# A change to a kernel

A Trainium2 kernel in raw Bass. Each change is traced through the code before it is run; then its result is given, and at the end why.

## The inputs

From the reference program:

~~~python
D_MODEL = 1024
BATCH = 1
SEQ = 512
DEPTH = 2
N_EVEN = (DEPTH + 1) // 2
N_ODD = DEPTH // 2
GDN_HEAD_DIM = 128
GDN_WIDTH = D_MODEL // 2
GDN_HEADS = GDN_WIDTH // GDN_HEAD_DIM
CONV_K = 4
CHUNK = 64
S5_WIDTH = D_MODEL - GDN_WIDTH
S5_GROUP = 16
S5_GROUPS = S5_WIDTH // S5_GROUP
S5_STATE = 64
SB_HEAD_DIM = 128
SB_HEADS = D_MODEL // SB_HEAD_DIM
QBLOCK = 128
FFN_HIDDEN = -(-8 * D_MODEL // (3 * 256)) * 256
EVEN_IN = 4 * GDN_WIDTH + 2 * GDN_HEADS + S5_WIDTH
NORM_EPS = 1e-6
kernel_name = "hybrid_gdn_s5_stickbreak_adaln"
~~~

The reference program's inputs, by name, type and shape:

~~~text
x: float32 [1, 512, 1024]
c: float32 [1, 1024]
ada_w: float32 [2, 1024, 6144]
ada_b: float32 [2, 6144]
norm_mix_w: float32 [2, 1024]
norm_ffn_w: float32 [2, 1024]
ffn_w_in: float32 [2, 1024, 5632]
ffn_w_out: float32 [2, 2816, 1024]
hy_w_in: float32 [1, 1024, 2568]
hy_conv_w: float32 [1, 4, 1536]
hy_a_log: float32 [1, 4]
hy_dt_bias: float32 [1, 4]
hy_head_norm_w: float32 [1, 128]
s5_lam_re: float32 [1, 32, 64]
s5_lam_im: float32 [1, 32, 64]
s5_log_dt: float32 [1, 32]
s5_b_re: float32 [1, 32, 64, 16]
s5_b_im: float32 [1, 32, 64, 16]
s5_c_re: float32 [1, 32, 16, 64]
s5_c_im: float32 [1, 32, 16, 64]
s5_d: float32 [1, 512]
s5_glu_w: float32 [1, 512, 512]
s5_glu_b: float32 [1, 512]
hy_w_out: float32 [1, 1024, 1024]
sb_w_in: float32 [1, 1024, 3072]
sb_w_out: float32 [1, 1024, 1024]
final_norm_w: float32 [1024]
~~~

## The kernel

This version passes the check below. Parts that the changes do not touch are left out, as marked.

~~~python
from contextlib import ExitStack
import numpy as np
import concourse.bass as bass
from concourse import mybir
F32 = mybir.dt.float32
F32R = mybir.dt.float32r
I32 = mybir.dt.int32
ALU = mybir.AluOpType
ACT = mybir.ActivationFunctionType
AX = mybir.AxisListType
P = 128
T = 512
D = 1024
KT = D // P
TT = T // P
# ... lines 16 to 20 left out
G, GH, GP = 32, 16, 64
PAIRS = G // 2
SC = 8
# ... lines 24 to 26 left out
B_U, B_QKV, B_Z, B_GLU, B_OUT0, B_FF0 = 0, 4, 16, 20, 24, 32
FF_UNITS = 2 * (HALVES[0] + HALVES[1]) + 2 * 16
B_SB = B_FF0 + FF_UNITS
# ... lines 30 to 50 left out
def trunk(nc, x, c, ada_w, ada_b, norm_mix_w, norm_ffn_w, ffn_w_in, ffn_w_out, hy_w_in, hy_conv_w,
# ... lines 52 to 55 left out
    with ctx:
        base = -(-nc.sbuf_base // 64) * 64
        def at(name, offset, shape, dt=F32):
            return nc.alloc_sbuf_tensor_at(name, shape, dt, offset=base + round(offset * KB))
        h = at("h", 0, [P, KT, T])
        raw = [at(f"raw{s}", 16 + 8 * s, [P, 2048]) for s in range(2)]
        whi = [at(f"whi{s}", 32 + 8 * s, [P, 2048], F32R) for s in range(2)]
        wlo = [at(f"wlo{s}", 48 + 8 * s, [P, 2048], F32R) for s in range(2)]
        hn_hi = at("hn_hi", 64, [P, KT, T], F32R)
        hn_lo = at("hn_lo", 80, [P, KT, T], F32R)
# ... lines 66 to 68 left out
        ada1_acc = at("ada1_acc", 168, [P, 3072])
        x_tok = at("x_tok", 64, [P, TT, D])
        x_sq = at("x_sq", 154, [P, TT, D])
# ... lines 72 to 78 stand in the diff
        bb_re, bb_im = (at(n, 117 + i, [P, PAIRS, GH]) for i, n in enumerate(("bb_re", "bb_im")))
        w_ba = at("w_ba", 119, [P, KT, 8])
        w_ba_hi, w_ba_lo = at("w_ba_hi", 119.25, [P, KT, 8], F32R), at("w_ba_lo", 119.5, [P, KT, 8], F32R)
        u_perm = at("u_perm", 96, [P, 4, SC, NC])
        v_re = at("v_re", 120, [P, PAIRS, SC + 1, GH])
        v_im = at("v_im", 129, [P, PAIRS, SC + 1, GH])
        m_in = at("m_in", 138, [P, G, P])
        u_rows = at("u_rows", 154, [P, G, NC])
        m_pair, u_pair = (t[:, :, :].rearrange("p (i two) m -> p i two m", two=2) for t in (m_in, u_rows))
        wt_re = at("wt_re", 178, [P, PAIRS, SC, GH])
# ... lines 89 to 95 stand in the diff
                        for i, n in enumerate(("pw_re", "pw_im")))
        f_co = at("f_co", 177.375, [P, 2, PAIRS])
        y_s5 = at("y_s5", 162, [P, 4, SC, NC])
# ... lines 99 to 127 left out
        ident, ones, triu, tril, below = (small(n, [P, P])
# ... lines 129 to 131 left out
        tmp = [small(f"tmp{i}", [P, T]) for i in range(2)]
        S = at("S", 194.5, [P, NH, P])
# ... lines 134 to 137 left out
        vec_a, vec_b = at("vec_a", 174.0, [96, P]), at("vec_b", 174.5, [93, P])
        ba_row = at("ba_row", 136, [8, T])
        vb = small("vb", [P, 93])
        ada_bias = small("ada_bias", [P, 96])
        mod = small("mod", [P, 96])
        c_col, c_act = small("c_col", [P, 8]), small("c_act", [P, 8])
        n_scale = small("n_scale", [P, KT])
        cst = small("cst", [P, 2])
        ss, rstd = small("ss", [P, TT]), small("rstd", [P, TT])
        ba = small("ba", [P, TT, 8])
# ... lines 148 to 155 left out
        lam = at("lam", 184, [P, 12, PAIRS])
        q_pw = at("q_pw", 200.5, [P, 2, SC, PAIRS])
        g_tq = at("g_tq", 176.0, [P, 4, PAIRS])
        bb_t = at("bb_t", 175.0, [P, PAIRS, GH])
        both_re, both_im = at("both_re", 112, [P, PAIRS, 48]), at("both_im", 115, [P, PAIRS, 48])
# ... lines 161 to 167 stand in the diff
        flat = banks[:, :, :].rearrange("p b t -> p (b t)")
        u_dram = nc.dram_tensor("u_rows_dram", [SC, W, NC], F32, kind="Internal").ap()
        y_dram = nc.dram_tensor("y_rows_dram", [SC, W, NC], F32, kind="Internal").ap()
        def sem(name):
            return ctx.enter_context(nc.semaphore(name))
        raw_in = [sem(f"raw{s}_loaded") for s in range(2)]
        hi_done, lo_done = sem("weights_hi_done"), sem("weights_lo_done")
        block_done, block_free = sem("block_done"), sem("block_free")
        x_in, vec_in, c_in, lam_in, bc_in, gdn_in = (sem(n) for n in (
# ... lines 177 to 179 left out
        vec_t, vec_ready, c_ready = sem("vectors_turned"), sem("vectors_ready"), sem("c_ready")
        x_t, x_done = sem("x_turned"), sem("x_copied")
        xn_tok, xn_t, xn_done = sem("x_normed"), sem("x_normed_turned"), sem("x_normed_copied")
        ada0_ld = [sem(f"ada0_loaded{s}") for s in range(2)]
        first_ld = [sem(f"ada_first{g}_loaded") for g in range(8)]
        ba_rows, ba_copied = sem("ba_rows_summed"), sem("ba_rows_copied")
        ada1_ld = [sem(f"ada1_loaded{s}") for s in range(2)]
        both_done = sem("both_groups_ready")
        sq_zero, shift_sum = sem("square_sums_zeroed"), sem("shift_columns_summed")
        ada_used, mod_sum, mod_done = sem("ada_tiles_used"), sem("mod_summed"), sem("mod_ready")
        sq_done, sq_added, ss_done = sem("squares_ready"), sem("squares_added"), sem("mean_square_ready")
        sd_done, diag_done, rb_done = sem("norm_root_ready"), sem("norm_diag_ready"), sem("norm_rows_ready")
        h_scaled, hi_norm, hn_done = sem("h_scaled"), sem("hn_hi_done"), sem("hn_done")
        dve_step, act_step, pool_step = sem("dve_steps"), sem("act_steps"), sem("pool_steps")
        dt_done, lam_exp, lam_trig = (sem(n) for n in ("dt_ready", "lambda_angles", "lambda_trig"))
        lam_t, pw_done, c_t, c_done, bb_done, v_done, wt_done, wt_t_done, w_done = (sem(n) for n in (
            "powers_turned", "powers_ready", "c_turned", "c_ready_s5", "b_bar_ready", "v_ready",
            "w_rows_ready", "w_turned", "w_ready"))
        m_zero, k_sum, k_done, m_done = (sem(n) for n in (
            "m_zeroed", "taps_summed", "taps_ready", "m_ready"))
        u_out, u_in, p_sum, p_done, scan_done = (sem(n) for n in (
# ... lines 201 to 206 left out
        ba_in, ba_split, ba_sum = (sem(n) for n in (
# ... lines 208 to 232 left out
        g_abs, g_ln, beta_done, o_red, oz_done, glu_hi = (sem(n) for n in (
# ... lines 234 to 260 left out
        def _(sp):
            def load_slot(n, s, views, first=False):
                if not first:
                    sp.wait_ge(lo_done, n - 1)
                for dst, src in views:
                    sp.dma_start(dst, src).then_inc(raw_in[s], 16)
            def cols(wt, col, k=KT, width=256):
                def views(s):
                    half = k // 2
                    dst = raw[s][:, 0:k * width].rearrange("p (k m) -> p k m", k=k)
                    src = wt[:, bass.ds(col, width)].rearrange("(k p) m -> p k m", p=P)
                    return [(dst[:, 0:half, :], src[:, 0:half, :]), (dst[:, half:k, :], src[:, half:k, :])]
                return views
            def ada0_tile(part, t):
                n = 8 * part + t
                if n >= 18:
                    sp.wait_ge(ada_used, n - 1)
                src = ada_w[0].rearrange("(p t) n -> p t n", t=8)[:, t, part * D:(part + 1) * D]
                sp.dma_start(ada0_in[n % 2][:, :], src).then_inc(ada0_ld[n % 2], 16)
# ... lines 280 to 284 left out
            for g in range(8):
# ... lines 286 to 288 left out
                if g == 3:
                    load_slot(0, 0, cols(w, U0)(0), first=True)
            load_slot(1, 1, cols(w, U0 + 256)(1), first=True)
            for s in range(2):
                load_slot(2 + s, s, cols(w, 256 * s)(s))
            sp.wait_ge(hn_done, KT)
            sp.dma_start(skip[:, :, :].rearrange("p g h -> p (g h)"), s5_d.to_broadcast([GH, W]))\
              .then_inc(skip_in, 16)
            for t in range(4):
# ... lines 298 to 308 stand in the diff
                ada0_tile(2, t)
                if t % 4 == 3:
                    load_slot(8 + t // 4, t // 4, cols(w, 256 * (6 + t // 4))(t // 4))
            for t in range(2):
                ada0_tile(3, t)
            sp.wait_ge(k_done, 8)
            sp.wait_ge(skip_done, 1)
            for j in range(1, SC):
                sp.dma_start(m_in[j * GH:(j + 1) * GH, :, j * GH:P],
                             m_in[0:GH, :, 0:P - j * GH]).then_inc(m_done, 16)
# ... lines 319 to 325 left out
            for i in range(SC):
# ... lines 327 to 329 left out
                sp.dma_start(y_dram[i].rearrange("(g h) c -> h g c", h=GH),
                             u_rows[i * GH:(i + 1) * GH, :, :]).then_inc(y_out, 16)
# ... lines 332 to 338 left out
            def ffn(layer, slot):
                first = 0
                for half, n_f in enumerate(HALVES):
                    def in_slots(i):
                        for s in range(2):
                            sp.wait_ge(lo_done, slot + 2 * i + s - 1)
                            dst = raw[s][:, :].rearrange("p (k two m) -> p k two m", k=KT, two=2)
                            for two in range(2):
                                src = ffn_w_in[layer][:, bass.ds(two * F + (first + s) * P + i * 256, P)]
                                sp.dma_start(dst[:, :, two, :], src.rearrange("(k p) m -> p k m", p=P))\
                                  .then_inc(raw_in[s], 16)
# ... lines 350 to 382 left out
        def _(pe):
# ... lines 384 to 387 left out
            def gemm(b, s, j, rhs_hi, rhs_lo, k_tiles=KT, width=256, units=1, last_tile=None):
                mh = whi[s][:, 0:k_tiles * width].rearrange("p (k m) -> p k m", k=k_tiles)
                ml = wlo[s][:, 0:k_tiles * width].rearrange("p (k m) -> p k m", k=k_tiles)
                c0, c1 = j * P, (j + 1) * P
                for k in range(k_tiles):
                    if last_tile is not None and k == k_tiles - 1:
                        pe.wait_ge(block_free, last_tile)
                    last = pass3(bank[b][:, :], mh[:, k, c0:c1], ml[:, k, c0:c1],
                                 rhs_hi[:, k, :], rhs_lo[:, k, :], k == 0, k == k_tiles - 1)
                last.then_inc(block_done, units)
            def slot_ready(n):
                pe.wait_ge(lo_done, n + 1)
            def four_blocks(slot, unit, rhs_hi, rhs_lo, k_tiles=KT, first=False):
                for s in range(2):
                    slot_ready(slot + s)
                    for j in range(2):
                        r = 2 * s + j
                        if not first:
                            pe.wait_ge(block_free, unit + r - 3)
                        gemm(r, s, j, rhs_hi, rhs_lo, k_tiles)
# ... lines 408 to 420 left out
            def norm(n, mods=()):
# ... lines 422 to 432 left out
                if mods:
                    pe.wait_ge(ada_used, 64)
# ... lines 435 to 440 left out
                if mods:
                    last.then_inc(mod_sum, 1)
            def mod_parts(part, accs, n_used, b=7):
                for n, acc in enumerate(accs):
                    pe.wait_ge(ada_used, n_used[n])
# ... lines 446 to 449 left out
                last.then_inc(mod_sum, 1)
# ... lines 451 to 455 left out
            def shift_tile(t):
                pe.wait_ge(first_ld[t // 2], 16)
                if t == 0:
                    pe.wait_ge(c_ready, 1)
                    pe.wait_ge(sq_zero, 1)
                    pe.matmul(bank[4][:, 0:KT], ones[:, :], sq_sum[:, 0:KT], start=True, stop=False)
                for k in range(KT):
                    last = pe.matmul(bank[4][:, k:k + 1], ada_first[t // 4][:, t % 4, k * P:(k + 1) * P],
                                     c_act[:, t:t + 1], start=False, stop=t == 7 and k == KT - 1)
                if t == 7:
                    last.then_inc(shift_sum, 1)
            pe.wait_ge(x_in, 16 * TT)
            for k in range(KT):
                if k >= 4:
                    pe.wait_ge(x_done, k - 3)
                for t in range(TT):
                    last = pe.transpose(bank[k % 4][:, t * P:(t + 1) * P], x_tok[:, t, k * P:(k + 1) * P],
# ... lines 473 to 486 stand in the diff
                if k >= 4:
                    pe.wait_ge(xn_done, k - 3)
                for t in range(TT):
# ... lines 490 to 495 stand in the diff
            as_tiles_come(0, B_U, 0, (0, 1), lambda w_: w_[:, :].rearrange("p (k two m) -> p k two m", k=KT, two=2))
            pe.wait_ge(lam_exp, 1)
            pe.wait_ge(ba_split, 2)
            for k in range(KT):
                last = pass3(bank[5][0:8, :], w_ba_hi[:, k, :], w_ba_lo[:, k, :], hn_hi[:, k, :],
                             hn_lo[:, k, :], k == 0, k == KT - 1)
            last.then_inc(ba_rows, 1)
            slot_ready(1)
            for j in range(2):
                gemm(2 + j, 1, j, hn_hi, hn_lo)
            pe.wait_ge(c_raw_in, 16 * 4)
            for part, b in enumerate((4, 6)):
# ... lines 508 to 529 stand in the diff
                    b = 4 + 2 * part + hb
                    for r in range(8):
                        for par in range(2):
                            i = 8 * hb + r
                            last = pe.matmul(bank[b][64 * par:64 * par + 64, r * NC:(r + 1) * NC],
                                             w_in[2 * part + hb][:, r, 64 * par:64 * par + 64],
                                             u_rows[:, 2 * i + par, :], start=True, stop=True)
                    last.then_inc(p_sum, 1)
            def squares_summed(w_, heads):
                for hd in heads:
                    pe.wait_ge(qk_sq, NH * w_ + hd + 1)
                    for c_ in range(TT):
                        last = pe.matmul(bank[6 - w_][:, TT * hd + c_:TT * hd + c_ + 1],
# ... lines 543 to 564 stand in the diff
                pe.wait_ge(g_abs, 1)
                pe.wait_ge(both_done, 1)
                pe.wait_ge(p_done, 4)
                pe.wait_ge(block_free, B_QKV + 6)
                for r in range(4):
                    for q, b in enumerate(TAP_BANKS):
                        pe.matmul(bank[b][0:48, r * P:(r + 1) * P], both_re[:, 4 * q + r, :],
                                  v_re[:, 4 * q + r, 0:SC, :], start=True, stop=False)
# ... lines 573 to 580 left out
                gl = g_log[:, :, :].rearrange("p c h -> p (c h)")
                pe.matmul(bank[7][:, 340:356], triu[:, :], gl, start=True, stop=True)
                pe.matmul(bank[7][:, 356:372], ones[:, :], gl, start=True, stop=True).then_inc(gc_sum, 1)
# ... lines 584 to 590 stand in the diff
            pe.wait_ge(gc_diff, 1)
            blocks_then(8, B_Z, {0: lambda: squares_summed(1, (2, 3)),
                                 1: lambda: mod_parts(2, ada0_acc, (24, 32))})
# ... lines 594 to 606 left out
            pe.wait_ge(mod_done, 2)
# ... lines 608 to 621 left out
            pe.wait_ge(m_done, 16 * (SC - 1))
# ... lines 623 to 760 left out
            def ffn(layer, slot, unit, n):
                for half, n_f in enumerate(HALVES):
# ... lines 763 to 784 left out
                    slot, unit = slot + n_f, unit + 2 * n_f
# ... lines 786 to 804 left out
                    slot, unit = slot + 8, unit + 16
# ... lines 806 to 808 left out
            def project(p_, m):
                kind, j = m // 2, m % 2
                s, unit = (p_ + kind) % 2, B_SB + 6 * p_ + m
# ... lines 812 to 942 left out
        def _(act):
            count = [0]
            def step(ins):
                count[0] += 1
                ins.then_inc(act_step, 1)
                act.wait_ge(act_step, count[0])
# ... lines 949 to 959 left out
            act.dma_start(vec_a[:, :], ada_b.rearrange("l (k p) -> (l k) p", p=P)).then_inc(vec_in, 16)
            act.dma_start(vec_b[NMIX:NMIX + 16, :], norm_mix_w.rearrange("l (k p) -> (l k) p", p=P))\
               .then_inc(vec_in, 16)
            act.dma_start(vec_b[NFFN:NFFN + 16, :], norm_ffn_w.rearrange("l (k p) -> (l k) p", p=P))\
               .then_inc(vec_in, 16)
            act.wait_ge(lam_in, 48)
            act.activation(lam_raw[:, 2, :].rearrange("i (two p) -> i two p", two=2),
                           lam_raw[:, 3, 0:2].unsqueeze(2).to_broadcast([16, 2, GP]), ACT.Exp).then_inc(dt_done, 1)
            act.dma_start(vec_b[NFIN:NFIN + 8, :], final_norm_w.rearrange("(k p) -> k p", p=P))\
               .then_inc(vec_in, 16)
            act.dma_start(vec_b[GLUB:GLUB + 4, :], s5_glu_b[0].rearrange("(k p) -> k p", p=P))\
               .then_inc(vec_in, 16)
            act.dma_start(vec_b[HNW:HNW + 1, :], hy_head_norm_w).then_inc(vec_in, 16)
            act.dma_start(vec_b[CONV:CONV + 48, :], hy_conv_w[0].rearrange("j (b p) -> (j b) p", p=P))\
               .then_inc(vec_in, 16)
            act.wait_ge(c_in, 16)
            act.activation(c_act[:, :], c_col[:, :], ACT.Silu).then_inc(c_ready, 1)
            def c_parts():
                act.wait_ge(c_t, 1)
# ... lines 979 to 983 left out
                last.then_inc(c_done, 1)
# ... lines 985 to 988 left out
            act.wait_ge(consts, 1)
            act.wait_ge(ss_done, 1)
            act.activation(rstd[:, :], ss[:, :], ACT.Sqrt, bias=EPS_C, scale=1.0 / D).then_inc(sd_done, 1)
# ... lines 992 to 1008 stand in the diff
                act.wait_ge(raw_in[s], raw_value(n))
                if not first:
                    act.wait_ge(block_done, 2 * (n - 1))
                act.activation(whi[s][:, 0:width], raw[s][:, 0:width], ACT.Copy).then_inc(hi_done, 1)
            def hi_at(n0, i, per, s, width=2048):
                act.wait_ge(raw_in[s], 32 * (n0 // 2 + 1) + 16 * per * i)
                act.wait_ge(block_done, 2 * (n0 - 1) + 2 * per * i)
                act.activation(whi[s][:, 0:width], raw[s][:, 0:width], ACT.Copy).then_inc(hi_done, 1)
            def raw_value(n):
                return 32 * (n // 2 + 1)
            def norm_hi(n, shift, tiles=range(KT)):
                for k in tiles:
                    act.wait_ge(h_scaled, 8 * n + k + 1)
                    act.activation(hn_hi[:, k, :], tmp[k % 2][:, :], ACT.Identity,
                                   bias=mod[:, shift + k:shift + k + 1]).then_inc(hi_norm, 1)
# ... lines 1024 to 1026 left out
            def square(value, n, m, i=None):
                at_ = m if i is None else m + 4 * i
                act.wait_ge(block_free, value)
                act.wait_ge(sq_added, 8 * n + at_)
                act.activation(sq[:, :], h[:, at_, :], ACT.Square).then_inc(sq_done, 1)
            act.wait_ge(h_scaled, 1)
            for k in range(KT):
                act.activation(hn_hi[:, k, :], x_n[:, k, :], ACT.Identity, bias=mod[:, k:k + 1],
                               scale=n_scale[:, k:k + 1]).then_inc(hi_norm, 1)
            hi(1, 1, first=True)
            act.wait_ge(ba_rows, 1)
            act.activation(ba_row[:, :], bank[5][0:8, :], ACT.Copy).then_inc(ba_copied, 1)
            act.wait_ge(gdn_in, 32)
            act.activation(neg_a[:, :], neg_a[:, :], ACT.Exp).then_inc(neg_a_done, 1)
            for r in range(4):
                act.wait_ge(block_done, B_U + r + 1)
                act.activation(u_perm[:, r, :, :], perm(bank[r]), ACT.Copy).then_inc(block_free, 1)
# ... lines 1044 to 1053 left out
            def qkv(i):
                def tap(r):
                    act.wait_ge(block_done, B_QKV + 4 * i + r + 1)
                    if i == 0 and r == 0:
                        act.wait_ge(u_out, 64)
                    w3 = vb[:, CONV + 36 + r + 4 * i:CONV + 37 + r + 4 * i]
                    act.activation(conv[:, i, r, :], bank[r], ACT.Identity, scale=w3).then_inc(conv_tap, 1)
                def silu(r):
                    act.wait_ge(block_free, B_QKV + 4 * i + r + 1)
                    act.activation(conv[:, i, r, :], conv[:, i, r, :], ACT.Silu).then_inc(silu_done, 1)
                def squares_of_last(r):
                    if i > 0:
# ... lines 1066 to 1088 stand in the diff
                act.activation(dst[:, 8 * (q % 2):8 * (q % 2) + 8, :],
                               bank[4 + q].rearrange("p (i c) -> p i c", c=NC), ACT.Copy).then_inc(p_done, 1)
            qkv(1)
            act.wait_ge(g_abs, 1)
            step(act.activation(g_t[0][:, :, :], g_t[0][:, :, :], ACT.Exp, scale=-1.0))
            act.activation(g_t[0][:, :, :], g_t[0][:, :, :], ACT.Ln, bias=ONE_C).then_inc(g_ln, 1)
            act.activation(beta[:, :, :], ba[:, :, 0:NH], ACT.Sigmoid).then_inc(beta_done, 1)
            act.wait_ge(m_zero, 1)
            for q, b in enumerate(TAP_BANKS):
                act.wait_ge(k_sum, q + 1)
                for par in range(2):
                    rows = slice(32 * par, 32 * par + GH)
                    act.activation(m_pair[0:GH, 4 * q:4 * q + 4, par, :],
                                   bank[b][rows, :].rearrange("p (g m) -> p g m", g=4), ACT.Copy).then_inc(k_done, 1)
# ... lines 1103 to 1110 left out
            def drain(name, hd, dst, func=ACT.Copy):
# ... lines 1112 to 1115 left out
            def drain_scaled(name, hd, dst, scale):
# ... lines 1117 to 1129 left out
            for r in range(4):
                act.wait_ge(block_done, B_Z + 4)
                act.activation(z_act[:, r, :], bank[r], ACT.Silu).then_inc(block_free, 1)
# ... lines 1133 to 1183 left out
            def ffn(layer, slot, unit, n):
                act.preload_act_table(ACT.Silu)
                hidden = FT * layer
                for half, n_f in enumerate(HALVES):
# ... lines 1188 to 1196 left out
                    slot, unit, hidden = slot + n_f, unit + 2 * n_f, hidden + n_f
# ... lines 1198 to 1214 left out
                    slot, unit = slot + 8, unit + 16
# ... lines 1216 to 1307 left out
        def _(dve):
            count = [0]
            def step(ins):
                count[0] += 1
                ins.then_inc(dve_step, 1)
                dve.wait_ge(dve_step, count[0])
            TTO, TS, STT = dve.tensor_tensor, dve.tensor_scalar, dve.scalar_tensor_tensor
            MUL, ADD, SUB, MAX, MIN = ALU.mult, ALU.add, ALU.subtract, ALU.max, ALU.min
# ... lines 1316 to 1346 left out
            def ada0_tile(part, t):
                n = 8 * part + t
                acc = ada0_acc[part % 2]
                if n == 8:
                    dve.wait_ge(c_ready, 1)
                if t == 0 and part % 2 == 0 and part > 0:
                    dve.wait_ge(mod_sum, part // 2)
                if n < 16:
                    dve.wait_ge(first_ld[n // 2], 16)
                    src = ada_first[n // 4][:, n % 4, :]
                else:
                    dve.wait_ge(ada0_ld[n % 2], 16 * (n // 2 - 7))
                    src = ada0_in[n % 2][:, :]
                if t == 0:
                    TS(acc[:, :], src, c_act[:, t:t + 1], None, MUL).then_inc(ada_used, 9 if n == 8 else 1)
                else:
                    dve.wait_ge(ada_used, n)
                    STT(acc[:, :], src, c_act[:, t:t + 1], acc[:, :], MUL, ADD)\
                        .then_inc(ada_used, 1)
            def mod_parts(n, part, parts=2):
                dve.wait_ge(mod_sum, n + 1)
                c_ = slice(8 * part, 8 * (part + parts))
                b = 3 if n in (2, 4) else 7
                TTO(mod[:, c_], bank[b][:, c_], ada_bias[:, c_], ADD).then_inc(mod_done, 1)
# ... lines 1371 to 1373 left out
            def lo(n, s, width=2048):
                dve.wait_ge(hi_done, n + 1)
                TTO(wlo[s][:, 0:width], raw[s][:, 0:width], whi[s][:, 0:width].bitcast(F32), SUB)\
                    .then_inc(lo_done, 1)
            def lo_half(n, half):
                dve.wait_ge(hi_done, n + 1)
# ... lines 1380 to 1386 left out
            def norm_apply(n, scale_w, shift, slot=None):
                dve.wait_ge(mod_done, (1, 3, 4, 5)[n])
# ... lines 1389 to 1393 left out
                def scaled(k):
                    if k >= 2:
                        dve.wait_ge(hn_done, 8 * n + k - 1)
                    STT(tmp[k % 2][:, :], h[:, k, :], n_scale[:, k:k + 1], bank[6], MUL, MUL)\
                        .then_inc(h_scaled, 1)
                def rest(k):
                    dve.wait_ge(hi_norm, 8 * n + k + 1)
                    STT(hn_lo[:, k, :], tmp[k % 2][:, :], mod[:, shift + k:shift + k + 1],
                        hn_hi[:, k, :].bitcast(F32), ADD, SUB).then_inc(hn_done, 1)
# ... lines 1403 to 1409 left out
                    lo_half(slot, 1).then_inc(lo_done, 1)
            def norm(n, scale_w, shift, slot=None):
                norm_diag(n)
# ... lines 1413 to 1444 stand in the diff
            step(TTO(re_1, L(6), L(10), MUL))
            step(TTO(im_1, L(6), L(11), MUL))
            step(TS(L(5), re_1, -1.0, None, ADD))
# ... lines 1448 to 1480 left out
            TTO(bb_im[:, :, :], bb_im[:, :, :], t0, ADD).then_inc(bb_done, 1)
# ... lines 1482 to 1484 left out
            def w_rows(part, half):
                a_, b_, dst, op = ((pr, pi, wt_re, SUB), (pi, pr, wt_im, ADD))[part]
                ii = slice(8 * half, 8 * half + 8)
                def b4(x_):
                    return x_[:, ii, :].unsqueeze(2).to_broadcast([P, 8, SC, GH])
                def p4(x_):
                    return x_[:, ii, :].unsqueeze(3).to_broadcast([P, 8, SC, GH])
                d_ = dst[:, ii, :, :]
                t_ = wt_t[:, :].rearrange("p (i j h) -> p i j h", i=8, j=SC)
                if part and not half:
                    dve.wait_ge(wt_done, 1)
                step(TTO(t_, b4(bb_im), p4(b_), MUL))
                step(TTO(d_, b4(bb_re), p4(a_), MUL))
                last = TTO(d_, d_, t_, op)
                if half:
# ... lines 1500 to 1518 stand in the diff
            def conv_block(i, r):
                dve.wait_ge(conv_tap, 4 * i + r + 1)
                for s in range(1, 4):
                    w_ = CONV + 12 * (3 - s) + 4 * i + r
                    d_ = conv[:, i, r, s:T]
                    last = STT(d_, bank[r][:, 0:T - s], vb[:, w_:w_ + 1], d_, MUL, ADD)
                    if s < 3:
                        step(last)
                last.then_inc(block_free, 1)
                if r == 1:
# ... lines 1529 to 1559 stand in the diff
                dve.tensor_copy(dst_[0:64, :, 0:GH], src_[0:64, :, :])
                last = dve.tensor_copy(dst_[64:P, :, 32:48], src_[64:P, :, :])
                if last_:
# ... lines 1563 to 1574 stand in the diff
            dve.tensor_copy(s_fac[:, :, :], bank[7][:, 356:372].rearrange("p (c n) -> p c n", c=TT))
            TTO(k_fac[:, :, :], bank[7][:, 356:372].rearrange("p (c n) -> p c n", c=TT), gc[:, :, :], SUB)\
                .then_inc(gc_diff, 1)
            conv_block(2, 0)
            dve.wait_ge(skip_in, 16)
            dve.wait_ge(k_done, 8)
            step(TTO(skip[:, :, :], skip[:, :, :], ident[0:GH, 0:GH].unsqueeze(1).to_broadcast([GH, G, GH]), MUL))
            TTO(m_in[0:GH, :, 0:GH], m_in[0:GH, :, 0:GH], skip[:, :, :], ADD).then_inc(skip_done, 1)
# ... lines 1583 to 1597 left out
            TS(k_minus[:, :, :], k_gain[:, :, :], -1.0, None, MUL).then_inc(k_cols, 1)
# ... lines 1599 to 1725 left out
            def ffn(layer, slot, unit, n, gate):
                hidden = FT * layer
                for half, n_f in enumerate(HALVES):
# ... lines 1729 to 1749 left out
                    slot, unit, hidden = slot + n_f, unit + 2 * n_f, hidden + n_f
# ... lines 1751 to 1771 left out
                    slot, unit = slot + 8, unit + 16
# ... lines 1773 to 1856 left out
            for t in range(3):
                TS(out_tok[:, t, :], out_tok[:, t, :], rstd[:, t:t + 1], None, MUL).then_inc(tok_dve, 1)
        @block.gpsimd
        def _(pool):
            count = [0]
            def step(ins):
                count[0] += 1
                ins.then_inc(pool_step, 1)
                pool.wait_ge(pool_step, count[0])
            MUL, ADD, SUB = ALU.mult, ALU.add, ALU.subtract
# ... lines 1867 to 1874 left out
            select(ident[:, :], [[-1, P]], 0, 1, ALU.not_equal, 1.0).then_inc(consts, 1)
# ... lines 1876 to 1900 left out
            for part, src in enumerate((s5_c_re, s5_c_im)):
                rows = src[0].rearrange("(q g) h p -> (g h) q p", q=4)
                for two in range(2):
                    pool.dma_start(c_raw[:, part, :, 64 * two:64 * two + 64], rows).then_inc(c_raw_in, 16)
            pool.dma_start(w_ba[:, :, :], hy_w_in[0][:, 4 * W:4 * W + 8].rearrange("(k p) n -> p k n", p=P))\
                .then_inc(ba_in, 16)
# ... lines 1907 to 1915 stand in the diff
            for src, by, dst, n in ((0, 0, 1, 1), (0, 1, 2, 2), (0, 3, 4, 4)):
                ar, ai = q_pw[:, 0, src:src + n, :], q_pw[:, 1, src:src + n, :]
                br = q_pw[:, 0, by:by + 1, :].to_broadcast([P, n, PAIRS])
                bi = q_pw[:, 1, by:by + 1, :].to_broadcast([P, n, PAIRS])
                dr, di = q_pw[:, 0, dst:dst + n, :], q_pw[:, 1, dst:dst + n, :]
                step(pool.tensor_tensor(q_t[:, 0:n, :], ai, bi, MUL))
                step(pool.tensor_tensor(dr, ar, br, MUL))
                step(pool.tensor_tensor(dr, dr, q_t[:, 0:n, :], SUB))
                step(pool.tensor_tensor(q_t[:, 0:n, :], ai, br, MUL))
# ... lines 1925 to 1931 stand in the diff
                n = int(np.prod(shape))
                ta, tb = scan_a[:, 0:n], scan_b[:, 0:n]
                if len(shape) == 2:
# ... lines 1935 to 1968 left out
            for hd in range(NH):
                wait_drained(pool, "lt", hd)
                wait_drained(pool, "at", hd)
                pool.tensor_tensor(DaT[:, hd, :, :], LT[:, hd, :, :],
                                   bd_upper[:, :].unsqueeze(1).to_broadcast([P, TT, P]), MUL).then_inc(dat_done, 1)
# ... lines 1974 to 2008 left out
~~~

## The check

Each version is built for the chip and then run in the instruction-level simulator with its race detector on. The run must end, and the outputs must be finite and agree with the reference within bounds. A version can fail by a data race, a semaphore race, a deadlock, NaN or inf, wrong values, a read of memory that it has not written, or a refusal by the build. The simulator fills memory that was never written with NaN and refuses most reads of bytes that still belong to an earlier tile.

## Change 1, to the kernel above

~~~diff
--- before.py
+++ after.py
@@ -72,7 +72,7 @@
         x_n = at("x_n", 120, [P, KT, T])
         lam_raw = at("lam_raw", 182, [16, 4, P])
         ada_first = [at(f"ada_first{g}", o, [P, 4, D]) for g, o in enumerate((48, 96, 138, 80))]
-        w_in = [at(f"w_in{n}", o, [P, PAIRS // 2, P]) for n, o in enumerate((104, 108, 120, 124))]
+        w_in = [at(f"w_in{n}", o, [P, PAIRS // 2, P]) for n, o in enumerate((104, 108, 138, 142))]
         b_re, b_im = (at(n, 112 + i, [P, PAIRS, GH]) for i, n in enumerate(("b_re", "b_im")))
         c_re, nc_re, nc_im = (at(n, 114 + i, [P, PAIRS, GH])
                               for i, n in enumerate(("c_re", "nc_re", "nc_im")))
@@ -89,7 +89,7 @@
         wt_im = at("wt_im", 162, [P, PAIRS, SC, GH])
         s_re, s_im = at("s_re", 162, [P, PAIRS, NC]), at("s_im", 166, [P, PAIRS, NC])
         c_raw = at("c_raw", 170, [P, 2, 4, P])
-        v_t = at("v_t", 178, [P, PAIRS // 2, SC + 1, GH])
+        v_t = at("v_t", 186, [P, 6, SC + 1, GH])
         wt_t = at("wt_t", 186, [P, 1024])
         scan_a, scan_b = at("scan_a", 170, [P, 49 * PAIRS]), at("scan_b", 173.125, [P, 49 * PAIRS])
         pw_re, pw_im = (at(n, 176.25 + 0.5625 * i, [P, SC + 1, PAIRS])
@@ -161,7 +161,7 @@
         tmp_o = [sq, diag[:, :, :].rearrange("p c i -> p (c i)")]
         assert base + cursor[0] * KB <= nc.sbuf_usable_end, cursor
         EPS_C, ONE_C = cst[:, 0:1], cst[:, 1:2]
-        TAP_BANKS = (1, 7, 4, 5)
+        TAP_BANKS, W_BANKS = (1, 7, 4, 5), (5, 7, 4)
         CONV, NMIX, NFFN, NFIN, GLUB, HNW = 0, 48, 64, 80, 88, 92
         banks = ctx.enter_context(nc.psum_tensor("banks", [P, 8, T], F32))
         bank = [banks[:, i, :] for i in range(8)]
@@ -298,11 +298,12 @@
                 sp.wait_ge(block_free, B_U + t + 1)
                 sp.dma_start(u_dram[:, t * P:(t + 1) * P, :].rearrange("j p c -> p j c"),
                              u_perm[:, t, :, :]).then_inc(u_out, 16)
+            load_slot(4, 0, cols(w, 256 * 2)(0))
             sp.wait_ge(u_out, 64)
             for j in range(SC):
                 sp.dma_start(u_rows[j * GH:(j + 1) * GH, :, :],
                              u_dram[j].rearrange("(g h) c -> h g c", h=GH)).then_inc(u_in, 16)
-            for n in range(4, 8):
+            for n in range(5, 8):
                 load_slot(n, n % 2, cols(w, 256 * (n - 2))(n % 2))
             sp.wait_ge(v_done, 1)
             for t in range(8):
@@ -473,14 +474,10 @@
                                         ident[:, :])
                 last.then_inc(x_t, 1)
                 if k == 3:
-                    for t in range(2):
-                        shift_tile(t)
-            for t in range(2, 8):
-                shift_tile(t)
-                if t == 5:
-                    pe.wait_ge(vec_in, 16 * 7)
-                    pe.transpose(bank[7][:, 96:192], vec_a[:, :], ident[0:96, 0:96])
-                    pe.transpose(bank[7][:, 192:285], vec_b[:, :], ident[0:93, 0:93]).then_inc(vec_t, 1)
+                    shift_tile(0)
+                    shift_tile(1)
+            shift_tile(2)
+            shift_tile(3)
             for k in range(KT):
                 pe.wait_ge(xn_tok, TT)
                 pe.wait_ge(x_done, min(KT, k + 5))
@@ -490,6 +487,12 @@
                     last = pe.transpose(bank[k % 4][:, t * P:(t + 1) * P], x_tok[:, t, k * P:(k + 1) * P],
                                         ident[:, :])
                 last.then_inc(xn_t, 1)
+            for t in range(4, 8):
+                shift_tile(t)
+                if t == 5:
+                    pe.wait_ge(vec_in, 16 * 7)
+                    pe.transpose(bank[7][:, 96:192], vec_a[:, :], ident[0:96, 0:96])
+                    pe.transpose(bank[7][:, 192:285], vec_b[:, :], ident[0:93, 0:93]).then_inc(vec_t, 1)
             pe.wait_ge(vec_ready, 1)
             mod_parts(1, ada0_acc[1:2], (16,))
             pe.wait_ge(xn_done, KT)
@@ -508,22 +511,41 @@
                 for q in range(4):
                     last = pe.transpose(bank[b][:, q * P:(q + 1) * P], c_raw[:, part, q, :], ident[:, :])
             last.then_inc(c_t, 1)
-            four_blocks(2, B_QKV, hn_hi, hn_lo)
-            pe.wait_ge(wt_done, 2)
-            pe.wait_ge(c_done, 1)
-            pe.wait_ge(ba_copied, 1)
-            for q in range(8):
-                src = (wt_re, wt_im)[q // 4]
-                b = 4 + q % 3
-                if q >= 3:
-                    pe.wait_ge(w_done, q - 2)
-                for r in range(4):
-                    i = 4 * (q % 4) + r
-                    last = pe.transpose(bank[b][:, r * P:(r + 1) * P],
-                                        src[:, i, :, :].rearrange("p j h -> p (j h)"), ident[:, :])
-                last.then_inc(wt_t_done, 1)
+            def ba_turned():
+                pe.wait_ge(c_done, 1)
+                for t in range(TT):
+                    last = pe.transpose(bank[6][:, 300 + 8 * t:308 + 8 * t], ba_row[:, t * P:(t + 1) * P],
+                                        ident[0:8, 0:8])
+                last.then_inc(ba_sum, 1)
+            def after_second():
+                w_turned(3, 3)
+                ba_turned()
+            def w_turned(first, n):
+                pe.wait_ge(wt_done, 2)
+                pe.wait_ge(ba_copied, 1)
+                for q in range(first, first + n):
+                    src = (wt_re, wt_im)[q // 4]
+                    if q == 2:
+                        pe.wait_ge(c_done, 1)
+                    if q >= 3:
+                        pe.wait_ge(w_done, q - 2)
+                    for r in range(4):
+                        i = 4 * (q % 4) + r
+                        last = pe.transpose(bank[W_BANKS[q % 3]][:, r * P:(r + 1) * P],
+                                            src[:, i, :, :].rearrange("p j h -> p (j h)"), ident[:, :])
+                    last.then_inc(wt_t_done, 1)
+            def blocks_then(slot, unit, then):
+                for s in range(2):
+                    slot_ready(slot + s)
+                    for j in range(2):
+                        r = 2 * s + j
+                        pe.wait_ge(block_free, unit + r - 3)
+                        gemm(r, s, j, hn_hi, hn_lo)
+                        if r in then:
+                            then[r]()
+            blocks_then(2, B_QKV, {0: lambda: w_turned(0, 3), 1: after_second, 2: lambda: w_turned(6, 2)})
             pe.wait_ge(w_done, 8)
-            pe.wait_ge(mod_done, 1)
+            pe.wait_ge(g_abs, 1)
             pe.wait_ge(u_in, 16 * SC)
             for part in range(2):
                 for hb in range(2):
@@ -543,22 +565,6 @@
                                          tmp_o[hd % 2][:, c_ * P:(c_ + 1) * P], ones[:, 0:1],
                                          start=True, stop=True)
                     last.then_inc(qk_sum, 1)
-            def ba_turned():
-                pe.wait_ge(p_done, 4)
-                pe.wait_ge(ba_copied, 1)
-                for t in range(TT):
-                    last = pe.transpose(bank[7][:, 300 + 8 * t:308 + 8 * t], ba_row[:, t * P:(t + 1) * P],
-                                        ident[0:8, 0:8])
-                last.then_inc(ba_sum, 1)
-            def blocks_then(slot, unit, then):
-                for s in range(2):
-                    slot_ready(slot + s)
-                    for j in range(2):
-                        r = 2 * s + j
-                        pe.wait_ge(block_free, unit + r - 3)
-                        gemm(r, s, j, hn_hi, hn_lo)
-                        if r in then:
-                            then[r]()
             def taps():
                 pe.wait_ge(bb_done, 1)
                 pe.wait_ge(v_done, 1)
@@ -584,7 +590,7 @@
             def after_first():
                 squares_summed(0, (2, 3))
                 gate_sums()
-            blocks_then(4, B_QKV + 4, {0: ba_turned, 2: lambda: squares_summed(0, (0, 1))})
+            blocks_then(4, B_QKV + 4, {2: lambda: squares_summed(0, (0, 1))})
             taps()
             pe.wait_ge(k_done, 2)
             blocks_then(6, B_QKV + 8, {0: after_first, 2: lambda: squares_summed(1, (0, 1))})
@@ -992,17 +998,18 @@
             for k in range(KT):
                 act.wait_ge(x_t, k + 1)
                 act.activation(h[:, k, :], bank[k % 4], ACT.Copy).then_inc(x_done, 1)
+                if k == 3:
+                    act.wait_ge(lam_exp, 1)
+                    act.activation(lam[:, 11, :], lam[:, 8, :], ACT.Sin)
+                    act.activation(lam[:, 10, :], lam[:, 7, :], ACT.Sin).then_inc(lam_trig, 1)
             act.wait_ge(diag_done, 1)
             for t in range(TT):
                 act.activation(x_tok[:, t, :], x_tok[:, t, :], ACT.Copy, scale=rstd[:, t:t + 1]).then_inc(xn_tok, 1)
-            act.wait_ge(lam_exp, 1)
-            act.activation(lam[:, 11, :], lam[:, 8, :], ACT.Sin)
-            act.activation(lam[:, 10, :], lam[:, 7, :], ACT.Sin).then_inc(lam_trig, 1)
-            act.wait_ge(raw_in[0], 32)
-            act.activation(whi[0][:, :], raw[0][:, :], ACT.Copy).then_inc(hi_done, 1)
             for k in range(KT):
                 act.wait_ge(xn_t, k + 1)
                 act.activation(x_n[:, k, :], bank[k % 4], ACT.Copy).then_inc(xn_done, 1)
+            act.wait_ge(raw_in[0], 32)
+            act.activation(whi[0][:, :], raw[0][:, :], ACT.Copy).then_inc(hi_done, 1)
             act.wait_ge(ba_in, 16)
             act.activation(w_ba_hi[:, :, :], w_ba[:, :, :], ACT.Copy).then_inc(ba_split, 1)
             def hi(n, s, width=2048, first=False):
@@ -1066,23 +1073,30 @@
                         squares(4 * (i - 1) + r)
                         squares(4 * (i - 1) + r + 1)
                 tap(0)
+                if i == 0:
+                    w_copied(0, 3)
                 tap(1)
                 squares_of_last(0)
                 silu(0)
                 hi_at(4, i, 2, 0)
+                if i == 0:
+                    w_copied(3, 3)
                 tap(2)
                 silu(1)
+                if i == 0:
+                    w_copied(6, 2)
                 tap(3)
                 squares_of_last(2)
                 silu(2)
                 hi_at(5, i, 2, 1)
                 silu(3)
+            def w_copied(first, n):
+                for q in range(first, first + n):
+                    act.wait_ge(wt_t_done, q + 1)
+                    act.activation(w_in[q // 2][:, 4 * (q % 2):4 * (q % 2) + 4, :],
+                                   bank[W_BANKS[q % 3]].rearrange("p (i m) -> p i m", i=4), ACT.Copy)\
+                       .then_inc(w_done, 1)
             qkv(0)
-            for q in range(8):
-                act.wait_ge(wt_t_done, q + 1)
-                act.activation(w_in[q // 2][:, 4 * (q % 2):4 * (q % 2) + 4, :],
-                               bank[4 + q % 3].rearrange("p (i m) -> p i m", i=4), ACT.Copy)\
-                   .then_inc(w_done, 1)
             for q in range(4):
                 act.wait_ge(p_sum, q + 1)
                 dst = (s_re, s_im)[q // 2]
@@ -1413,32 +1427,6 @@
                 norm_apply(n, scale_w, shift, slot)
             dve.wait_ge(sd_done, 1)
             dve.reciprocal(rstd[:, :], rstd[:, :]).then_inc(diag_done, 1)
-            for t in range(4):
-                ada0_tile(1, t)
-            dve.wait_ge(vec_t, 1)
-            dve.tensor_copy(ada_bias[:, :], bank[7][:, 96:192])
-            dve.tensor_copy(vb[:, :], bank[7][:, 192:285]).then_inc(vec_ready, 1)
-            for t in range(4, 8):
-                ada0_tile(1, t)
-            dve.wait_ge(shift_sum, 1)
-            lo(0, 0)
-            dve.wait_ge(mod_sum, 1)
-            TTO(mod[:, 0:8], bank[4][:, 0:KT], ada_bias[:, 0:8], ADD)
-            TTO(mod[:, 8:16], bank[7][:, 8:16], ada_bias[:, 8:16], ADD).then_inc(mod_done, 1)
-            dve.wait_ge(mod_done, 1)
-            step(STT(n_scale[:, :], mod[:, 8:16], 1.0, vb[:, NMIX:NMIX + 8], ADD, MUL))
-            dve.wait_ge(xn_done, KT)
-            for k in range(KT):
-                if k >= 2:
-                    dve.wait_ge(hn_done, k - 1)
-                TS(tmp[k % 2][:, :], x_n[:, k, :], n_scale[:, k:k + 1], mod[:, k:k + 1], MUL, ADD)\
-                    .then_inc(h_scaled, 1)
-                dve.wait_ge(hi_norm, k + 1)
-                dve.wait_ge(h_scaled, k + 1)
-                TTO(hn_lo[:, k, :], tmp[k % 2][:, :], hn_hi[:, k, :].bitcast(F32), SUB).then_inc(hn_done, 1)
-            dve.wait_ge(ba_split, 1)
-            TTO(w_ba_lo[:, :, :], w_ba[:, :, :], w_ba_hi[:, :, :].bitcast(F32), SUB).then_inc(ba_split, 1)
-            lo(1, 1)
             dve.wait_ge(lam_trig, 1)
             dve.wait_ge(pw0_done, 1)
             re_1, im_1 = pw_re[:, 1, :], pw_im[:, 1, :]
@@ -1500,19 +1488,52 @@
                     last.then_inc(wt_done, 1)
                 else:
                     step(last)
-            def v_rows(which, half):
-                ii = slice(8 * half, 8 * half + 8)
+            w_rows(0, 0)
+            w_rows(0, 1)
+            for t in range(4):
+                ada0_tile(1, t)
+            dve.wait_ge(vec_t, 1)
+            dve.tensor_copy(ada_bias[:, :], bank[7][:, 96:192])
+            dve.tensor_copy(vb[:, :], bank[7][:, 192:285]).then_inc(vec_ready, 1)
+            for t in range(4, 8):
+                ada0_tile(1, t)
+            dve.wait_ge(shift_sum, 1)
+            lo(0, 0)
+            dve.wait_ge(mod_sum, 1)
+            TTO(mod[:, 0:8], bank[4][:, 0:KT], ada_bias[:, 0:8], ADD)
+            TTO(mod[:, 8:16], bank[7][:, 8:16], ada_bias[:, 8:16], ADD).then_inc(mod_done, 1)
+            dve.wait_ge(mod_done, 1)
+            step(STT(n_scale[:, :], mod[:, 8:16], 1.0, vb[:, NMIX:NMIX + 8], ADD, MUL))
+            dve.wait_ge(xn_done, KT)
+            for k in range(KT):
+                if k >= 2:
+                    dve.wait_ge(hn_done, k - 1)
+                TS(tmp[k % 2][:, :], x_n[:, k, :], n_scale[:, k:k + 1], mod[:, k:k + 1], MUL, ADD)\
+                    .then_inc(h_scaled, 1)
+                dve.wait_ge(hi_norm, k + 1)
+                dve.wait_ge(h_scaled, k + 1)
+                TTO(hn_lo[:, k, :], tmp[k % 2][:, :], hn_hi[:, k, :].bitcast(F32), SUB).then_inc(hn_done, 1)
+            dve.wait_ge(ba_split, 1)
+            TTO(w_ba_lo[:, :, :], w_ba[:, :, :], w_ba_hi[:, :, :].bitcast(F32), SUB).then_inc(ba_split, 1)
+            lo(1, 1)
+            w_rows(1, 0)
+            w_rows(1, 1)
+            lo(2, 0)
+            lo(3, 1)
+            def v_rows(which, chunk):
+                ii = slice((0, 6, 11)[chunk], (6, 11, 16)[chunk])
+                n = ii.stop - ii.start
                 def c4(x_):
-                    return x_[:, ii, :].unsqueeze(2).to_broadcast([P, 8, SC + 1, GH])
+                    return x_[:, ii, :].unsqueeze(2).to_broadcast([P, n, SC + 1, GH])
                 def p4(x_):
-                    return x_[:, :, ii].rearrange("p k i -> p i k").unsqueeze(3).to_broadcast([P, 8, SC + 1, GH])
+                    return x_[:, :, ii].rearrange("p k i -> p i k").unsqueeze(3).to_broadcast([P, n, SC + 1, GH])
                 dst, a_, b_ = ((v_re, c_re, nc_im), (v_im, nc_im, nc_re))[which]
-                t_, d_ = v_t[:, :, :, :], dst[:, ii, :, :]
+                t_, d_ = v_t[:, 0:n, :, :], dst[:, ii, :, :]
                 dve.wait_ge(c_done, 1)
                 step(TTO(t_, c4(b_), p4(pw_im), MUL))
                 step(TTO(d_, c4(a_), p4(pw_re), MUL))
                 last = TTO(d_, d_, t_, ADD)
-                if which and half:
+                if which and chunk == 2:
                     last.then_inc(v_done, 1)
                 else:
                     step(last)
@@ -1529,31 +1550,25 @@
                     lo(4 + 2 * i, 0)
                 if r == 3:
                     lo(5 + 2 * i, 1)
-            w_rows(0, 0)
-            lo(2, 0)
-            w_rows(0, 1)
-            lo(3, 1)
-            w_rows(1, 0)
+            dve.wait_ge(wt_done, 2)
+            v_rows(0, 0)
             conv_block(0, 0)
-            w_rows(1, 1)
-            for r in range(1, 4):
-                conv_block(0, r)
-            dve.wait_ge(p_sum, 4)
-            v_rows(0, 0)
             v_rows(0, 1)
-            conv_block(1, 0)
+            conv_block(0, 1)
+            v_rows(0, 2)
+            conv_block(0, 2)
             dve.wait_ge(ba_sum, 1)
-            step(dve.tensor_copy(ba[:, :, :], bank[7][:, 300:332].rearrange("p (c n) -> p c n", c=TT)))
+            step(dve.tensor_copy(ba[:, :, :], bank[6][:, 300:332].rearrange("p (c n) -> p c n", c=TT)))
             dve.wait_ge(gdn_in, 32)
             dve.wait_ge(neg_a_done, 1)
             a4 = ba[:, :, NH:2 * NH]
             step(TTO(a4, a4, dt_b[:, :].unsqueeze(1).to_broadcast([P, TT, NH]), ADD))
             step(TS(g_t[0][:, :, :], a4, -1.0, None, MUL))
             TTO(g_t[0][:, :, :], g_t[0][:, :, :], a4, MAX).then_inc(g_abs, 1)
-            conv_block(1, 1)
             v_rows(1, 0)
-            conv_block(1, 2)
+            conv_block(0, 3)
             v_rows(1, 1)
+            v_rows(1, 2)
             dve.wait_ge(v_done, 1)
             for src_, dst_, last_ in ((bb_re, both_re, 0), (bb_im, both_im, 1)):
                 step(dve.memset(dst_[:, :, :], 0.0))
@@ -1563,12 +1578,19 @@
                     last.then_inc(both_done, 1)
                 else:
                     step(last)
+            conv_block(1, 0)
+            conv_block(1, 1)
+            for t in range(2):
+                ada0_tile(2, t)
+            conv_block(1, 2)
+            for t in range(2, 4):
+                ada0_tile(2, t)
             conv_block(1, 3)
             dve.wait_ge(g_ln, 1)
             step(STT(g_t[1][:, :, :], a4, 0.0, g_t[0][:, :, :], MAX, ADD))
             STT(g_log[:, :, :], g_t[1][:, :, :], -1.0,
                 neg_a[:, :].unsqueeze(1).to_broadcast([P, TT, NH]), MUL, MUL).then_inc(g_done, 1)
-            for t in range(8):
+            for t in range(4, 8):
                 ada0_tile(2, t)
             dve.wait_ge(gc_sum, 1)
             step(dve.tensor_copy(gc[:, :, :], bank[7][:, 340:356].rearrange("p (c n) -> p c n", c=TT)))
@@ -1907,9 +1929,8 @@
             pool.dma_start(neg_a[:, :], hy_a_log.to_broadcast([P, NH]))\
                 .then_inc(gdn_in, 16)
             pool.dma_start(dt_b[:, :], hy_dt_bias.to_broadcast([P, NH])).then_inc(gdn_in, 16)
-            pool.wait_ge(ada_used, 12)
-            pool.memset(m_in[:, :, :], 0.0).then_inc(m_zero, 1)
             pool.wait_ge(pw_done, 1)
+            pool.wait_ge(shift_sum, 1)
             pool.tensor_copy(q_pw[:, 0, 0, :], pw_re[:, SC, :])
             step(pool.tensor_copy(q_pw[:, 1, 0, :], pw_im[:, SC, :]))
             q_t = g_tq[:, :, :]
@@ -1925,7 +1946,7 @@
                 step(pool.tensor_tensor(di, ar, bi, MUL))
                 step(pool.tensor_tensor(di, di, q_t[:, 0:n, :], ADD))
             pool.wait_ge(p_done, 4)
-            pool.wait_ge(c_t, 1)
+            pool.memset(m_in[:, :, :], 0.0).then_inc(m_zero, 1)
             xr = s_re[:, :, :].rearrange("p i (b s) -> p i b s", s=8)
             xi = s_im[:, :, :].rearrange("p i (b s) -> p i b s", s=8)
             def advance(dr, di, sr, si, cr, ci, shape):
~~~

### Trace

1. The diff, in order.
 - `w_in` 2 and 3 move from 120/124 to 138/142 KiB (4 KiB each).
 - `v_t` moves from 178 to 186 and shrinks to `[P, 6, 9, 16]`, 3456 bytes.
 - `W_BANKS = (5, 7, 4)` replaces banks 4, 5, 6.
 - SP issues slot 4's load before the wait for `u_out` 64.
 - PE runs shift tiles 4 to 7 and the `vec_a`/`vec_b` transposes after the normed x transposes.
 - PE splits the W transposes among QKV blocks; `ba_turned` moves to bank 6; the wait on `mod_done` 1 becomes `g_abs` 1.
 - ACT moves the Sin pair inside the x copies, moves `whi[0]` later, and interleaves `w_copied` into `qkv(0)`.
 - DVE runs the S5 preparation before `ada0_tile(1, ...)`, cuts `v_rows` into three chunks, and moves the beta work and `ada0_tile(2, ...)`.
 - Pool waits for `shift_sum` before the powers and clears `m_in` after `p_done` 4.

2. `w_in[2:4]` covers 138 to 146, inside `m_in` (138 to 154) and `ada_first[2]` (138 to 154). Does a W copy land before `ada_first[2]` is dead? Its readers are `shift_tile` on PE (tiles 8..11 of part 1 by DVE also use it: n = 8..11, `ada_first[2]`). W copies need `wt_t_done`, which PE issues after its first slot gemms, hence after `shift_sum` and after hn. DVE reads finished before `mod_sum`, through `ada_used` 16. Closed. The `m_in` memset now waits for `p_done` 4; `p_done` follows `p_sum` 4, the last reads of `w_in`. Closed.

3. `v_t` at 186 to 189.375 shares bytes with `wt_t` (186 to 190). `w_rows` runs on DVE, and `dve.wait_ge(wt_done, 2)` precedes the first `v_rows`. `wt_done` increments: the last op of `w_rows(0, 1)` and of `w_rows(1, 1)`, total 2. The last op reads `t_`, so its completion frees it. `lam` at 184 has 12*16*4 = 768 bytes, ending 184.75. Chunk sizes are 6, 5, 5, all at most 6. Closed.

4. `v_re` at 120 to 129 and `v_im` 129 to 138 overlap `x_n` (120 to 136) and `ba_row` (136 to 138). `x_n` readers: DVE's own TS, ordered through DVE's wait on `h_scaled`, and ACT's `hn_hi`, ordered through `hi_norm`. `v_im` is written by `v_rows(1, 0)`; the last reader of `ba_row` is PE's `ba_turned`, and DVE waits `ba_sum` 1 before the beta work, ahead of `v_rows(1, 0)`. Closed. `v_re` formerly overlapped `w_in` 2/3, and `v_t` at 178 overlapped `wt_re` (178 to 186); both overlaps are gone, which explains the removal of `p_sum` 4.

5. Bank use on PE. Banks 0 to 3 hold QKV blocks. After block 0, `w_turned(0, 3)` writes banks 5, 7, 4. Bank 5 was read by ACT's `ba_row` copy: `ba_copied` is waited. Bank 7 was read by DVE for `ada_bias`, `vb` and `mod[8:16]`; W transposes need `wt_done` 2, which DVE gives after these. Bank 4 holds C transposes, read by `c_parts`; q == 2 waits `c_done`. Bank 4's `shift` columns were read by DVE before. q = 3 waits `w_done` 1, q = 4 `w_done` 2, q = 5 `w_done` 3, q = 6 `w_done` 4, q = 7 `w_done` 5. Each names the copy three earlier, so same-bank reuse is ordered.

6. `ba_turned` writes bank 6 columns 300 to 331. Bank 6 held C part 1; it waits `c_done`. DVE copies from bank 6 after `ba_sum`. Next bank 6 users are `p_sum` part 1 hb 0 (b = 6), after `g_abs` 1, and `squares_summed(0, ...)`. `g_abs` comes after the DVE copy on DVE, with `step` between. Closed. The PE groups use banks 4, 5, 6, 7 and need W copies done: `w_done` 8. Closed. Dropping `mod_done` 1 is covered, since `wt_done` 2 follows the `mod` write in DVE order.

7. Is there a cycle in the QKV section? PE block 0, wait `block_free` B_U + 1. PE `w_turned(0, 3)` needs `wt_done` 2, `ba_copied`, `c_done`. ACT: `tap(0)` needs block 0 and `u_out` 64; `w_copied(0, 3)`; `tap(1)` needs block 1. PE block 1, then q = 3..5 need `w_done` 1..3: supplied before `tap(1)`. ACT then `silu(0)` needs `conv_block(0, 0)`, on DVE after `v_rows(0, 0)`, which needs `c_done`: early. `hi_at(4, 0, 2, 0)` needs `raw_in[0]` 32*3 = 96 and `block_done` 6. `block_done` 6 means B_U's four plus blocks 0 and 1. Slot 4 loads wait `lo_done` 3. DVE gives `lo(2, 0)` before `wt_done` 2. SP's early load waits for that and stands behind SP's waits for `hn_done` and for `block_free` up to B_U + 4. Closed. Then `w_copied(3, 3)` follows; PE block 2 is next and `slot_ready(3)` needs `lo_done` 4: `lo(3, 1)` precedes. PE q = 6, 7 need `w_done` 4, 5: from `w_copied(3, 3)`. ACT `tap(2)` needs block 2, `silu(1)` needs `conv_block(0, 1)`, then `w_copied(6, 2)`. DVE's `conv_block(0, 1)` may call `lo(4, 0)`, needing `hi_done` 5: before `tap(2)` on ACT. Closed. `conv_block(0, 3)` runs `lo(5, 1)`, needing ACT's `hi_at(5)` after `silu(2)`; slot 5's load waits `lo_done` 4 after `u_in` issue. DVE then waits `ba_sum`, issued after block 1. No cycle.

8. `lo(2, 0)` and `lo(3, 1)` on DVE need `hi_done` 3 and 4. ACT's `hi(2, ...)` is unprinted but sits near `B_U` copying; it waits `block_done` 2*(n-1), i.e. 2 and 4. PE B_U gemms need slots 0 and 1: earlier `lo`. PE then waits `c_raw_in`. No `wt_done` is needed. Closed, subject to the omitted ACT lines.

9. The early part. DVE now waits `lam_trig` before `ada0_tile(1, ...)`. ACT's Sin pair sits after k == 3 copies and needs `lam_exp`, which comes from unprinted DVE lines. Could `lam_exp` depend on something after x copies? DVE waits `sd_done` after ACT copies; the `lam_exp` lines lie before `sd_done` in DVE's left-out part or in Pool's. If they followed a wait on squares of x (read from `x_tok`), no dependence on `h` exists. PE waits only `lam_exp` elsewhere. Left out; no cycle is shown.

10. Space conflict of the moved DVE S5 work: it now runs while `ada_first`, `x_tok` and `x_sq` may be live. `bb_re/bb_im` at 117 to 119, `b_re/b_im` 112 to 114, `c_re` 114 up, `ada_first[1]` at 96 to 112: clear. `wt_re` at 178 to 186, written by `w_rows(0, ·)`; `lam` occupies 184 to 184.75. `w_rows(0, 1)` writes pairs 8 to 15, bytes 182 to 186, and so overwrites `lam`; lambda uses on DVE are over. ACT's Sin is complete. `x_sq` is 154 to 170; `wt_im` at 162 comes later. `bb_t` 175 to 176, `vec_a` at 174.0 to 174.5 and `vec_b` 174.5 to 175: clear. `pw_re` sits at 176.25. `ada1_acc` 168 to 180 is later.

11. `vec_a` and `vec_b` stay live until PE's transposes, now later. `scan_b` and `scan_a` come after. Pool's `g_tq` at 176 waits `pw_done` and now `shift_sum`; `g_tq` ends 176.25. `q_pw` at 200.5 is 1 KiB. Which early occupant lies there is hidden; the added `shift_sum` wait is consistent with guarding it.

12. x_n banks: shift tiles 4..7 write bank 4, transposes bank 7, normed x banks 0 to 3. `ada_first[3]` at 80 to 96 overlaps only `hn_lo`/`x_tok` (64 to 80) boundary; `hn_lo` writes follow `mod_sum`. `shift_tile(t)` reads `ada_first[t // 4]`, so 0 and 1 only. `ada_first[0]` at 48 to 64 overlaps `wlo[0]`; `lo(0, 0)` follows `shift_sum`. The accumulation group in bank 4 stays open across transposes in other banks, which by the Trainium skill's PSUM page clear only their own bank. `x_n` at 120 is clear of `ada_first[1]`. PE's transposes of normed x are before shift 4; ACT writes `x_n` over 120 to 136 while `b`/`c`/`bb` stay below 120. `w_ba` at 119 to 119.75 is clear.

13. `both_re` (112 to 115) and `both_im` (115 to 118) overwrite `b_re`, `c_re`, `nc` and `bb`. DVE waits `v_done` before. `memset both_im` covers 115 to 118, including `bb_re` (117 to 118), already copied into `both_re` with a `step`; `bb_im` at 118. Closed. Pool's `m_zero` after `p_done` feeds ACT's tap copies, which come after ACT's own `p_done`; no cycle. `conv_block(1, 0)` `lo` calls and `ada0_tile(2, 0)` need `mod_sum` 1, already met; `ada0_ld` has SP loads gated by `v_done`, met by then. SP loads slot 6, 7 first, needing `lo_done` 5 and 6: `lo(5, 1)` in `conv_block(0, 3)` gives 6. `v_done` comes after. Slot 8 (`t % 4 == 3`) waits `lo_done` 7, from `conv_block(1, 1)`. That precedes tiles 2 and 3; tile 3 is issued before slot 8. Tiles 4 to 7 follow slot 8 and need only that. Closed.

14. The riskiest access is the W copies over `m_in` bytes, closed by `pool.wait_ge(p_done, 4)` before the memset. No fault stands in the printed lines; the residual doubt lies in the hidden producers of `lam_exp` and the early occupants. The forecast is that the version passes.

Verdict before the run: it passes the check (chance of passing: 73 in 100).

### Result

The version passed the check.

## Why change 1 passed

A near version failed with a data race:

~~~text
RaceCondition: Single-core race (core 0)
WRITE(v_im_87) without proper synchronization with prior op READ(ba_row_160) which is PE instruction #487, but this WRITE is only synchronized with PE instructions through #398.
Prior Instruction I-1486 :  PE Matmult wait:S[ba_rows_copied]>=1 out=[dt.float32@banks_set+3884:[[4096, 128], [1, 8]]] in=[dt.float32@ident_142_set:[[128, 8], [1, 8]], dt.float32@ba_row_160_set:[[512, 8], [1, 128]]] start_tensor_calc=True stop_tensor_calc=True is_transpose=True tile_size=(32, 128) tile_position=(0, 0) 
[cut]
~~~

From that version to this one:

~~~diff
--- before.py
+++ after.py
@@ -512,4 +512,13 @@
                     last = pe.transpose(bank[b][:, q * P:(q + 1) * P], c_raw[:, part, q, :], ident[:, :])
             last.then_inc(c_t, 1)
+            def ba_turned():
+                pe.wait_ge(c_done, 1)
+                for t in range(TT):
+                    last = pe.transpose(bank[6][:, 300 + 8 * t:308 + 8 * t], ba_row[:, t * P:(t + 1) * P],
+                                        ident[0:8, 0:8])
+                last.then_inc(ba_sum, 1)
+            def after_second():
+                w_turned(3, 3)
+                ba_turned()
             def w_turned(first, n):
                 pe.wait_ge(wt_done, 2)
@@ -535,7 +544,7 @@
                         if r in then:
                             then[r]()
-            blocks_then(2, B_QKV, {0: lambda: w_turned(0, 3), 1: lambda: w_turned(3, 3), 2: lambda: w_turned(6, 2)})
+            blocks_then(2, B_QKV, {0: lambda: w_turned(0, 3), 1: after_second, 2: lambda: w_turned(6, 2)})
             pe.wait_ge(w_done, 8)
-            pe.wait_ge(mod_done, 1)
+            pe.wait_ge(g_abs, 1)
             pe.wait_ge(u_in, 16 * SC)
             for part in range(2):
@@ -557,11 +566,4 @@
                                          start=True, stop=True)
                     last.then_inc(qk_sum, 1)
-            def ba_turned():
-                pe.wait_ge(p_done, 4)
-                pe.wait_ge(ba_copied, 1)
-                for t in range(TT):
-                    last = pe.transpose(bank[7][:, 300 + 8 * t:308 + 8 * t], ba_row[:, t * P:(t + 1) * P],
-                                        ident[0:8, 0:8])
-                last.then_inc(ba_sum, 1)
             def taps():
                 pe.wait_ge(bb_done, 1)
@@ -589,5 +591,5 @@
                 squares_summed(0, (2, 3))
                 gate_sums()
-            blocks_then(4, B_QKV + 4, {0: ba_turned, 2: lambda: squares_summed(0, (0, 1))})
+            blocks_then(4, B_QKV + 4, {2: lambda: squares_summed(0, (0, 1))})
             taps()
             pe.wait_ge(k_done, 2)
@@ -1556,4 +1558,12 @@
             v_rows(0, 2)
             conv_block(0, 2)
+            dve.wait_ge(ba_sum, 1)
+            step(dve.tensor_copy(ba[:, :, :], bank[6][:, 300:332].rearrange("p (c n) -> p c n", c=TT)))
+            dve.wait_ge(gdn_in, 32)
+            dve.wait_ge(neg_a_done, 1)
+            a4 = ba[:, :, NH:2 * NH]
+            step(TTO(a4, a4, dt_b[:, :].unsqueeze(1).to_broadcast([P, TT, NH]), ADD))
+            step(TS(g_t[0][:, :, :], a4, -1.0, None, MUL))
+            TTO(g_t[0][:, :, :], g_t[0][:, :, :], a4, MAX).then_inc(g_abs, 1)
             v_rows(1, 0)
             conv_block(0, 3)
@@ -1570,12 +1580,4 @@
                     step(last)
             conv_block(1, 0)
-            dve.wait_ge(ba_sum, 1)
-            step(dve.tensor_copy(ba[:, :, :], bank[7][:, 300:332].rearrange("p (c n) -> p c n", c=TT)))
-            dve.wait_ge(gdn_in, 32)
-            dve.wait_ge(neg_a_done, 1)
-            a4 = ba[:, :, NH:2 * NH]
-            step(TTO(a4, a4, dt_b[:, :].unsqueeze(1).to_broadcast([P, TT, NH]), ADD))
-            step(TS(g_t[0][:, :, :], a4, -1.0, None, MUL))
-            TTO(g_t[0][:, :, :], g_t[0][:, :, :], a4, MAX).then_inc(g_abs, 1)
             conv_block(1, 1)
             for t in range(2):
~~~

Both versions place `ba_row` at 136 (2 KiB) inside `v_im`, at 129 for 9 KiB, so to 138. `v_rows(1, 2)` fills pairs 11 to 15, the bytes that reach `ba_row`. PE's `ba_turned` must therefore have read `ba_row` before DVE writes them.

The rule is in the code and the message: a write over bytes another engine reads needs a wait from which that read's completion follows, directly or through another engine. Here `dve.wait_ge(ba_sum, 1)` stands ahead of `v_rows(1, 0)`, and `last.then_inc(ba_sum, 1)` is on the last transpose.

In the near version that wait came after all `v_rows` and after `conv_block(1, 0)`. The message names the pair: WRITE(v_im_87) against READ(ba_row_160), PE #487, with the write synchronized only through #398. Its output offset 3884 is 7 * 512 + 300, the old `bank[7][:, 300 + 8 * t...]`.

The earlier wait is sound only because the transposes moved too. They now follow block 1 in `after_second`, in bank 6, outside `W_BANKS`, after `pe.wait_ge(c_done, 1)`. Left after `p_done` 4, they would deadlock: ACT gives `p_done` only after `qkv(0)`, whose `silu(3)` waits for `conv_block(0, 3)`, which DVE now runs after the moved `ba_sum` wait. `pe.wait_ge(g_abs, 1)` then keeps the scan matmuls off bank 6 until DVE has copied it.

On a chip. No chip run of this version is shown, and a pass in the simulator leaves that open.

The trace in hindsight. The forecast was right. Step 4 decided it, naming the `ba_row`/`v_im` overlap and the `ba_sum` wait; step 6 closed bank 6.

False:
- Step 2, "`shift_tile` on PE" as a reader of `ada_first[2]`: it reads `ada_first[t // 4]`, so 0 and 1.
- Step 7, "DVE gives `lo(2, 0)` before `wt_done` 2": `w_rows(1, 1)` comes first; and "DVE then waits `ba_sum`": that wait stands before `conv_block(0, 3)`, not after it.
- Step 9, "DVE waits `sd_done` after ACT copies": ACT gives `sd_done` before its x copies.
- Step 12, "overlaps only `hn_lo`/`x_tok` (64 to 80) boundary": `hn_lo` is 80 to 96, all of `ada_first[3]`.
- Step 13, "`conv_block(1, 0)` `lo` calls": it makes none, since `lo` runs only for `r` 1 and 3, and `lo` waits `hi_done`, not `mod_sum`; and "need only that": tiles 4 to 7 also wait `ada_used` 19 to 22.

Steps 8, 9, 10 and 11 leaned on left-out lines; the pass settles their doubts in the simulator only.

To carry over. When a change moves writes to a buffer earlier, list each name sharing its bytes and check that the writer waits, directly or through another engine, for the last reader on another engine; when a wait moves up, check that the producer of its semaphore is not behind work the waiter still owes.
